# A change to a kernel

A Trainium2 kernel in Tile. Each change is traced through the code before it is run; then its result is given, and at the end why.

## The inputs

From the reference program:

~~~python
D_MODEL = 1024
BATCH = 1
SEQ = 256
DEPTH = 2
HEAD_DIM = 64
ROPE_THETA = 10000.0
NEG_INF = -1e30
BIG_SCORE = 1e30
LN_EPS = 1e-5
Q_BLOCK = 128
A_HEADS = 4
A_VDIM = 2 * HEAD_DIM
B_HEADS = 8
B_KV_HEADS = 2
IDX_HEADS = 4
IDX_DIM = 64
DSA_TOPK = 256
DSA_Q_CHUNK = 64
C_HEADS = 8
MOBA_BLOCK = 256
MOBA_TOPK = 3
MOBA_Q_CHUNK = 16
D_HEADS = 8
D_KV_HEADS = 2
NSA_CMP_LEN = 32
NSA_CMP_STRIDE = 16
NSA_SLC_BLOCK = 64
NSA_SLC_TOPK = 16
NSA_WINDOW = 512
NSA_PHI_HIDDEN = 256
NSA_Q_CHUNK = 32
F_DENSE = 2816
N_EXPERTS = 8
TOP_K = 2
F_EXPERT = 3584
MOE_BLOCK = 256
DN_ALPHA = (2 * DEPTH) ** 0.25
DN_BETA = (8 * DEPTH) ** -0.25
N_EVEN = (DEPTH + 1) // 2
N_ODD = DEPTH // 2
A_QK = A_HEADS * 2 * HEAD_DIM
A_V = A_HEADS * A_VDIM
B_Q = B_HEADS * HEAD_DIM
B_KV = B_KV_HEADS * HEAD_DIM
I_Q = IDX_HEADS * IDX_DIM
EVEN_SIZES = (A_QK, A_QK, A_V, B_Q, B_KV, B_KV, I_Q, IDX_DIM, IDX_HEADS)
P_EVEN = sum(EVEN_SIZES)
D_MIX_EVEN = A_V + B_Q
C_QKV = C_HEADS * HEAD_DIM
def setup_inputs(seed: int = 0) -> dict:
    key = jax.random.key(seed)
    keys = iter(jax.random.split(key, 32))
    def nrm(shape, scale):
        return jax.random.normal(next(keys), shape, F32) * scale
    d = D_MODEL
    return {
        'x': nrm((BATCH, SEQ, d), 1.0),
        'ev_w_in': nrm((N_EVEN, d, P_EVEN), d ** -0.5),
        'ev_w_out': nrm((N_EVEN, D_MIX_EVEN, d), D_MIX_EVEN ** -0.5 * DN_BETA),
        'dif_lambda': nrm((N_EVEN, 4, HEAD_DIM), 0.1),
        'dif_subln': 1.0 + nrm((N_EVEN, A_VDIM), 0.05),
        'ffd_w_gate': nrm((N_EVEN, d, F_DENSE), d ** -0.5),
        'ffd_w_up': nrm((N_EVEN, d, F_DENSE), d ** -0.5),
        'ffd_w_down': nrm((N_EVEN, F_DENSE, d), F_DENSE ** -0.5 * DN_BETA),
        'od_w_in': nrm((N_ODD, d, P_ODD), d ** -0.5),
        'od_w_out': nrm((N_ODD, D_MIX_ODD, d), D_MIX_ODD ** -0.5 * DN_BETA),
        'nsa_gate_b': nrm((N_ODD, D_HEADS * 3), 0.01),
        'nsa_pe': nrm((N_ODD, 2, NSA_CMP_LEN, HEAD_DIM), 0.1),
        'nsa_phi_w1': nrm((N_ODD, 2, NSA_CMP_LEN * HEAD_DIM, NSA_PHI_HIDDEN), (NSA_CMP_LEN * HEAD_DIM) ** -0.5),
        'nsa_phi_w2': nrm((N_ODD, 2, NSA_PHI_HIDDEN, HEAD_DIM), NSA_PHI_HIDDEN ** -0.5),
        'moe_w_router': nrm((N_ODD, d, N_EXPERTS), d ** -0.5),
        'moe_b_router': nrm((N_ODD, N_EXPERTS), 0.01),
        'moe_w_gate': nrm((N_ODD, N_EXPERTS, d, F_EXPERT), d ** -0.5),
        'moe_w_up': nrm((N_ODD, N_EXPERTS, d, F_EXPERT), d ** -0.5),
        'moe_w_down': nrm((N_ODD, N_EXPERTS, F_EXPERT, d), F_EXPERT ** -0.5 * DN_BETA),
        'ln_mix_g': 1.0 + nrm((DEPTH, d), 0.05),
        'ln_mix_b': nrm((DEPTH, d), 0.02),
        'ln_ffn_g': 1.0 + nrm((DEPTH, d), 0.05),
        'ln_ffn_b': nrm((DEPTH, d), 0.02),
    }
def setup_inputs(seed=0):
    import zlib
    import numpy as np
    out = dict(_drawn_inputs(seed))
    spreads = {}
    factors = {'dif_lambda': 8.0,
     'dif_subln': 4.201,
     'nsa_gate_b': 64.0,
     'nsa_pe': 6.195,
     'moe_b_router': 21.673}
    for name, (base, spread) in spreads.items():
        noise = np.random.default_rng([zlib.crc32(name.encode()), seed]).standard_normal(out[name].shape)
        drawn = base * np.exp(spread * noise) if base else spread * noise
        out[name] = jnp.asarray(drawn.astype(out[name].dtype))
    for name, factor in factors.items():
        out[name] = (out[name] * factor).astype(out[name].dtype)
    return out
~~~

## The kernel

This version passes the check below. Parts that the changes do not touch are left out, as marked.

~~~python
import math
from contextlib import ExitStack, contextmanager, nullcontext
import concourse.bass as bass
import concourse.tile as tile
from concourse import mybir
from concourse._compat import with_exitstack
F32 = mybir.dt.float32
F32R = mybir.dt.float32r
BF16 = mybir.dt.bfloat16
U32 = mybir.dt.uint32
I32 = mybir.dt.int32
AF = mybir.ActivationFunctionType
ALU = mybir.AluOpType
AX = mybir.AxisListType
P = 128
S = 256
D = 1024
NT = 2
KD = D // P
NEG = -1e30
GONE = -3e38
F_DENSE = 2816
NE = 8
F_EXP = 3584
EPS = 1e-5
ALPHA = 4 ** 0.25
LAM_INIT = 0.8 - 0.6 * math.exp(0.0)
TOPK = 64
NCMP = 15
TPG = 1
NRAW = 4
NSPLIT = 5
NRAW2 = 21
@with_exitstack
def hybrid_kernel(ctx, tc, x, ev_w_in, ev_w_out, dif_lambda, dif_subln, ffd_w_gate, ffd_w_up, ffd_w_down,
# ... lines 36 to 39 left out
    PSUM = bass.MemoryType.PSUM
    def mkpool(name, bufs=1, side="left", **kw):
        return tc.tile_pool(name=name, bufs=bufs, side=side, reuse_waits="tile", **kw)
    const = ctx.enter_context(mkpool("const"))
    wraw = ctx.enter_context(mkpool("wraw", NRAW))
    act = ctx.enter_context(mkpool("act"))
    wsplit = ctx.enter_context(mkpool("wsplit", NSPLIT))
    fctx = ctx.enter_context(ExitStack())
    split_pools = [wsplit] * NSPLIT
    nsplit = [0]
    NEXTRA = 2 * (8 - NSPLIT)
    @contextmanager
    def products_in_order():
        traced = nc.cur_bb.bb.instructions
        last = traced[-1]
        yield
        start = next(k for k in reversed(range(len(traced))) if traced[k] is last) + 1
        todo = [i for i in traced[start:] if i.engine == mybir.EngineType.PE]
        for a, b in zip(todo, todo[1:]):
            tc.add_manual_dep(b, a.name, mybir.DependencyInfo(mybir.DependencyClass.NoSync,
                                                              mybir.DependencyReason.DATA), reason="in order")
    @contextmanager
    def more_raw(name, n, first=0):
        with mkpool(name, n) as pool:
            raw_pools.append((pool, n))
            nraw[0] = first
            yield
            raw_pools.pop()
            nraw[0] = 0
    @contextmanager
    def more_split(name, side="left", first=0):
        with mkpool(name, 8 - NSPLIT, side) as pool:
            split_pools.extend([pool] * (8 - NSPLIT))
            nsplit[0] = first
            yield
            del split_pools[NSPLIT:]
            nsplit[0] = 0
    lnp = fctx.enter_context(mkpool("lnp"))
    fr = fctx.enter_context(mkpool("fr"))
    raw_pools = [(wraw, NRAW)]
    nraw = [0]
    xt = act.tile([P, NT, D], F32, tag="res", name="x0", bufs=2)
    rt = fr.tile([P, NT, 5, 32], F32, name="rt")
    colrow = const.tile([P, P], F32, name="colrow")
    nc.gpsimd.iota(colrow, pattern=[[1, P]], base=0, channel_multiplier=-1, allow_small_or_imprecise_dtypes=True)
    ident = const.tile([P, P], F32, name="ident")
    nc.vector.tensor_scalar(ident, colrow, 0.0, None, op0=ALU.is_equal)
    identb = const.tile([P, P], BF16, name="identb")
    nc.vector.tensor_copy(identb, ident)
    causalb = const.tile([P, P], BF16, name="causalb")
    nc.vector.tensor_scalar(causalb, colrow, 0.0, NEG, op0=ALU.is_gt, op1=ALU.mult)
    loads = []
    def raw_tile():
        n = nraw[0] % sum(b for _, b in raw_pools)
        nraw[0] += 1
        for pool, b in raw_pools:
            if n < b:
                return pool.tile([P, 1024], F32, tag="raw", name="raw")
            n -= b
    def load_raw(src, kt, n):
        raws = []
        step = max(1, min(kt, 1024 // n))
        for k0 in range(0, kt, step):
            kk = min(step, kt - k0)
            raw = raw_tile()
            rv = raw[:, :kk * n]
            ld = nc.sync.dma_start(rv.rearrange("p (k n) -> p k n", n=n),
                                   src[k0 * P:(k0 + kk) * P, :].rearrange("(k p) n -> p k n", p=P))
            loads.append(ld.ins)
            raws.append((rv, kk, n))
        return raws
    def behind(ins):
        return tc.issue_after(ins) if ins is not None else nullcontext()
    def split_w(raws, after=()):
        ps_ = []
        for i, (rv, kk, n) in enumerate(raws):
# ... lines 116 to 118 left out
            wh = pool.tile([P, 1024], F32R, tag="wh", name="wh")
            wl = pool.tile([P, 1024], F32R, tag="wl", name="wl")
            nc.scalar.copy(wh[:, :w], rv)
            with behind(after[i] if i < len(after) else None):
                nc.vector.tensor_tensor(wl[:, :w], rv, wh[:, :w].bitcast(F32), ALU.subtract)
            for k in range(0, w, n):
                ps_.append((wh[:, k:k + n], wl[:, k:k + n]))
        return ps_
    def load_w(src, kt, n, after=()):
        return split_w(load_raw(src, kt, n), after)
    def mm3(ps, pairs, first=True, last=True):
        n = len(pairs)
        for i, ((ah, al), (wh, wl)) in enumerate(pairs):
            nc.tensor.matmul(ps, ah, wh, start=first and i == 0, stop=False)
            nc.tensor.matmul(ps, ah, wl, start=False, stop=False)
            nc.tensor.matmul(ps, al, wh, start=False, stop=last and i == n - 1)
    lowed = []
    def split_psum(hi, lo, ps, scale=None):
        if scale is None:
            nc.scalar.copy(hi, ps)
            lowed.append(nc.vector.tensor_tensor(lo, ps, hi.bitcast(F32), ALU.subtract).ins)
        else:
            nc.scalar.activation(hi, ps, AF.Copy, scale=scale)
            nc.vector.scalar_tensor_tensor(lo, ps, scale, hi.bitcast(F32), op0=ALU.mult, op1=ALU.subtract)
    def transposed(pool, tag, src, hi, lo, n):
        for i0 in range(0, n, 4):
            m = min(4, n - i0)
            ps = pool.tile([P, 4, P], F32, tag=tag, name="tps")
            for i in range(m):
                nc.tensor.transpose(ps[:, i], src[:, (i0 + i) * P:(i0 + i + 1) * P], ident)
            split_psum(hi[:, i0:i0 + m], lo[:, i0:i0 + m], ps[:, :m])
    def parts_tiles():
        return [(fr.tile([P, KD, P], F32R, tag="xTh", name="xTh", bufs=3),
                 fr.tile([P, KD, P], F32R, tag="xTl", name="xTl", bufs=3)) for _ in range(NT)]
    def parts(tiles, k):
        return tiles[0][:, k], tiles[1][:, k]
    def x_parts(src):
        ts = (fr.tile([P, KD, P], F32R, tag="xTh", name="xTh", bufs=3),
              fr.tile([P, KD, P], F32R, tag="xTl", name="xTl", bufs=3))
        transposed(at, "sp", src, ts[0], ts[1], KD)
        return [parts(ts, k) for k in range(KD)]
    def rsqrt(pool, v, scale, eps, w):
        y = pool.tile([P, w], F32, tag="rsq_y", name="rsq_y", bufs=2)
        q = pool.tile([P, w], F32, tag="rsq_q", name="rsq_q", bufs=2)
        m = pool.tile([P, w], F32, tag="rsq_m", name="rsq_m", bufs=2)
        nc.vector.tensor_scalar(m, v, -0.5 * scale, -0.5 * eps, op0=ALU.mult, op1=ALU.add)
        nc.vector.tensor_scalar(q.bitcast(I32), m.bitcast(I32), 1, 2, op0=ALU.logical_shift_left,
                                op1=ALU.logical_shift_right)
        nc.vector.tensor_scalar(y.bitcast(I32), q.bitcast(I32), -1.0, float(0x5f3759df - 0x00400000),
                                op0=ALU.mult, op1=ALU.add)
        for _ in range(3):
            if w == 1:
                nc.vector.tensor_scalar(q, y, y, m, op0=ALU.mult, op1=ALU.mult)
                nc.vector.tensor_scalar(y, q, 1.5, y, op0=ALU.add, op1=ALU.mult)
            else:
                nc.vector.tensor_tensor(q, y, y, ALU.mult)
                nc.vector.tensor_tensor(q, q, m, ALU.mult)
                nc.vector.scalar_tensor_tensor(y, q, 1.5, y, op0=ALU.add, op1=ALU.mult)
        return y
    def ln_rows(l, i, q=nc.gpsimd, alloc=None):
        g, b = [alloc() if alloc else lnp.tile([P, D], F32, tag=n, name=n) for n in ("lng", "lnb")]
        gv, bv_ = ((ln_mix_g, ln_mix_b), (ln_ffn_g, ln_ffn_b))[i]
        q.dma_start(g, gv[l:l + 1, :].to_broadcast([P, D]))
        q.dma_start(b, bv_[l:l + 1, :].to_broadcast([P, D]))
        return g, b
    def layer_stats(z):
        st = act.tile([P, 2, 6], F32, tag="ln_st", name="ln_st", bufs=2)
        mv = act.tile([P, 2], F32, tag="ln_mv", name="ln_mv", bufs=2)
        for h in range(2):
            nc.vector.bn_stats(st[:, h], z[:, h * 512:(h + 1) * 512])
        nc.vector.bn_aggr(mv, st.rearrange("p a b -> p (a b)"))
        return mv[:, 0:1], rsqrt(act, mv[:, 1:2], 1.0, EPS, 1)
    normed = []
    def normalize(z, mu, r, g, b, y):
        cs = [slice(h * 512, (h + 1) * 512) for h in range(2)]
        for c in cs:
            nc.vector.scalar_tensor_tensor(y[:, c], z[:, c], mu, g[:, c], op0=ALU.subtract, op1=ALU.mult)
        for c in cs:
            last = nc.vector.scalar_tensor_tensor(y[:, c], y[:, c], r, b[:, c], op0=ALU.mult, op1=ALU.add)
        normed.append(last.ins)
    def layer_norm(z, g, b, y=None):
        mu, r = layer_stats(z)
        normalize(z, mu, r, g, b, z if y is None else y)
        return mu, r
    mm = fctx.enter_context(mkpool("mm", 2, space=PSUM))
    at = fctx.enter_context(mkpool("at", 2, space=PSUM))
    TAGS = ("sps", "ips", "hps", "dtps", "x3ps", "lg")
    def bank(shape=(P, 512), name="bk"):
        return at.tile(list(shape), F32, tag="sp" if name in TAGS else "at", name=name)
    def mbank(name, tag="mm"):
        return mm.tile([P, 512], F32, tag=tag, name=name)
# ... lines 210 to 223 left out
    def mixer_out(ws, mp_, res, y, t, order, z=None):
        z = y[:, t] if z is None else z
        ps = [mbank("mops", "mo") for _ in range(2)]
        for i in order:
            for c in range(2):
                mm3(ps[c], [(parts(mp_[t], k), ws[c][k]) for k in range(4 * i, 4 * i + 4)],
                    first=i == order[0], last=i == order[1])
        for c in range(2):
            cs = slice(c * 512, (c + 1) * 512)
            nc.vector.scalar_tensor_tensor(z[:, cs], res[:, t, cs], ALPHA, ps[c], op0=ALU.mult, op1=ALU.add)
        return layer_norm(z, *gb, y[:, t])
    def project(xp, src, n, consume, raws=None, after=()):
        w = split_w(raws or load_raw(src, KD, n), after)
        for t in range(NT):
            ps = mbank("mmps")
            mm3(ps[:, :n], list(zip(xp[t], w)))
            consume(t, ps)
    def rope(pool, ps, nh, t, dst, scaled=False, gqa=False):
# ... lines 242 to 245 left out
        a = pool.tile([P, 8, 2, 32], F32, tag="rope_a", name="rope_a", bufs=2)
        u = pool.tile([P, 8, 2, 32], F32, tag="rope_u", name="rope_u", bufs=2)
# ... lines 248 to 259 left out
    def evac(dst, src):
        flip[0] ^= 1
        if flip[0]:
            nc.scalar.copy(dst, src)
        else:
            nc.vector.tensor_copy(dst, src)
    def to_heads(dst, srcs, t):
        ps = bank((P, 4, P), "hps")
        for i, s in enumerate(srcs):
            nc.tensor.transpose(ps[:, i], s, ident)
        evac(dst[:, :, t * P:(t + 1) * P], ps[:, :len(srcs)])
    def to_blocks(dst, srcs, t):
        ps = bank((P, 4, P), "hps")
        for i, s in enumerate(srcs):
            nc.tensor.transpose(ps[:, i], s, ident)
        for half in range(2):
            r = slice(half * 64, half * 64 + 64)
            evac(dst[r, :, half, t * P:(t + 1) * P], ps[r, :len(srcs)])
    def blocks_tile(pool, n, name):
        b = pool.tile([P, n, 2, S], F32, name=name)
        nc.gpsimd.memset(b[0:64, :, 1], 0.0)
        nc.gpsimd.memset(b[64:128, :, 0], 0.0)
        return b
    def pairs_of(r):
        return [r[:, i * P:(i + 1) * P] for i in range(r.shape[-1] // P)]
    def softmax8(pool, qT, kb_, kslot, qt, maskb, sums):
        nk = (qt + 1) * P
        ns = 512 // (2 * nk)
        nm = pool.tile([P, 8], F32, tag="nm", name="nm", bufs=3)
        e = [pool.tile([P, 4, S], F32, tag="e", name="e", bufs=NE_) for _ in range(2)]
# ... lines 290 to 303 left out
    def scale8(e, f, nk):
        for i in range(8):
            ei = e[i // 4][:, i % 4, :nk]
            nc.vector.tensor_scalar(ei, ei, f[:, i:i + 1], None, op0=ALU.mult)
    def pv_T(pool, oT, e, qt, vsl, shared, first=True, last=True):
        for kb in range(qt + 1):
            for half in range(2):
# ... lines 311 to 313 left out
                pT = pool.tile([P, 4, P], F32, tag="pT", name="pT", bufs=3)
# ... lines 315 to 323 left out
    def weighted(pool, q, kb_, kslot, qt, maskb, gate_=None):
        sums = pool.tile([P, 8], F32, tag="sums", name="sums", bufs=3)
        e = softmax8(pool, q, kb_, kslot, qt, maskb, sums)
        rs = pool.tile([P, 8], F32, tag="rs", name="rs", bufs=3)
        nc.vector.reciprocal(rs, sums)
        if gate_ is not None:
            nc.vector.tensor_tensor(rs.rearrange("p (r g) -> p r g", g=2), rs.rearrange("p (r g) -> p r g", g=2),
                                    gate_, ALU.mult)
        scale8(e, rs, (qt + 1) * P)
        return e
    wr = const.tile([P, KD, NE], F32, name="wr")
    br = const.tile([P, NE], F32, name="br")
# ... lines 336 to 346 left out
    NE_ = 4
    bkB = blocks_tile(ap, 1, "bkB")
    bv = ap.tile([P, NT, P], F32, name="bv")
    iqT = ap.tile([P, 2, S], F32, name="iqT")
    ikB = blocks_tile(ap, 1, "ikB")
    iw = ap.tile([P, NT, 4], F32, name="iw")
    bqT = ap.tile([P, 4, S], F32, name="bqT")
    aqT = ap.tile([P, 4, S], F32, name="aqT")
    akB = blocks_tile(ap, 4, "akB")
    av = ap.tile([P, NT, 512], F32, name="av")
    roped = lambda: ap.tile([P, 512], F32, tag="roped", name="roped", bufs=2)
    def c_b(t, ps):
        r = roped()
        rope(ap, ps[:, 0:128], 2, t, r[:, 0:128])
        rope(ap, ps[:, 256:512], 4, t, r[:, 256:512])
        nc.scalar.copy(bv[:, t], ps[:, 128:256])
        to_blocks(bkB, [r[:, 0:128]], t)
        to_heads(iqT, [r[:, 256:384], r[:, 384:512]], t)
    def c_i(t, ps):
        r = roped()
        rope(ap, ps[:, 0:64], 1, t, r[:, 0:64])
        nc.vector.tensor_copy(r[:, 64:128], r[:, 0:64])
        nc.vector.tensor_copy(iw[:, t], ps[:, 64:68])
        to_blocks(ikB, [r[:, 0:128]], t)
    def c_rope(to, dst, scaled, gqa=False):
        def f(t, ps):
            r = roped()
            rope(ap, ps, 8, t, r, scaled, gqa)
            to(dst, pairs_of(r), t)
        return f
# ... lines 377 to 379 left out
    for qt in range(NT):
        nk = (qt + 1) * P
        rl = ap.tile([P, 4, S], F32, tag="e", name="rl", bufs=NE_)
# ... lines 383 to 389 left out
        sc = ap.tile([P, S], F32, tag="score", name="score", bufs=2)
# ... lines 391 to 395 left out
        m8 = ap.tile([P, 8], F32, tag="m8", name="m8", bufs=2)
        for _ in range(TOPK // 8):
            nc.vector.max(m8, sc[:, :nk])
            nc.vector.match_replace(sc[:, :nk], m8, sc[:, :nk], GONE)
        sb = ap.tile([P, nk], BF16, name=f"selb{qt}")
# ... lines 401 to 403 left out
    def dsa_probs(qt):
        return weighted(ap, bqT, bkB, lambda s: 0, qt, selb[qt])
    def dsa_out(qt, e):
        oT = mbank("oT", "mo").rearrange("p (s q) -> p s q", q=P)
        pv_T(ap, oT, e, qt, lambda g, kb: bv[:, kb, g * 64:g * 64 + 64], True)
        split_psum(mixp[qt][0][:, 4:8], mixp[qt][1][:, 4:8], oT)
    def diff_probs(qt):
        nk = (qt + 1) * P
        sums = ap.tile([P, 8], F32, tag="sums", name="sums", bufs=3)
        e = softmax8(ap, aqT, akB, lambda s: s, qt, causalb, sums)
        rs = ap.tile([P, 8], F32, tag="rs", name="rs", bufs=3)
        nc.vector.reciprocal(rs, sums)
        cf = ap.tile([P, 4], F32, tag="cf", name="cf", bufs=2)
        nc.vector.scalar_tensor_tensor(cf, sums[:, 0::2], nlam, rs[:, 1::2], op0=ALU.mult, op1=ALU.mult)
        w = ap.tile([P, 4, S], F32, tag="dw", name="dw", bufs=2)
# ... lines 419 to 423 left out
    def diff_out(qt, w, rs):
        o = mbank("ops", "mo").rearrange("p (s q) -> p s q", q=P)
        for kb in range(qt + 1):
# ... lines 427 to 429 left out
            pT = ap.tile([P, 4, P], F32, tag="pT", name="pT", bufs=3)
# ... lines 431 to 434 left out
        ms = ap.tile([P, 4], F32, tag="ms", name="ms", bufs=2)
        sq = ap.tile([P, 4, P], F32, tag="rope_a", name="sq", bufs=2)
# ... lines 437 to 439 left out
        rq = ap.tile([P, 4], F32, tag="rq", name="rq", bufs=2)
# ... lines 441 to 444 left out
        on = ap.tile([P, 4, P], F32, tag="rope_u", name="on", bufs=2)
# ... lines 446 to 450 left out
    x1 = act.tile([P, NT, D], F32, tag="res", name="x1", bufs=2)
# ... lines 452 to 455 left out
    lam4 = ap.tile([P, 4, 64], F32, name="lam4")
    subln = ap.tile([P, 1], F32, name="subln")
# ... lines 458 to 460 left out
    lamp = ap.tile([P, 2, 64], F32, name="lamp")
    nc.vector.tensor_tensor(lamp, lam4[:, 0::2], lam4[:, 1::2], ALU.mult)
    lams = ap.tile([P, 2], F32, name="lams")
    nc.vector.tensor_reduce(lams, lamp, axis=AX.X, op=ALU.add)
    nc.scalar.activation(lams, lams, AF.Exp)
    nlam = ap.tile([P, 1], F32, name="nlam")
# ... lines 467 to 487 left out
    x2 = act.tile([P, NT, D], F32, tag="res", name="x2", bufs=2)
    with more_split("splitf", "right", NSPLIT), mkpool("ffn") as fp, more_raw("rawf", NEXTRA):
        g, b = gb
        KF = F_DENSE // P
        x1p.append(x_parts(x1[:, 1]))
        hT = [(fp.tile([P, KF, P], F32R, name=f"hTh{t}"), fp.tile([P, KF, P], F32R, name=f"hTl{t}"))
              for t in range(NT)]
        for c0 in range(0, F_DENSE, 512):
# ... lines 496 to 499 left out
            for t in range(NT):
# ... lines 501 to 504 left out
                h = fp.tile([P, 512], F32, tag="h", name="h", bufs=2)
# ... lines 506 to 539 left out
    NE_ = 4
    w1 = od_w_in[0]
    dqT = lp.tile([P, 4, S], F32, tag="e", name="dqT", bufs=NE_)
    drT = ap.tile([P, 4, S], F32, name="drT")
    cqT = lp.tile([P, 4, S], F32, name="cqT")
    cv = lp.tile([P, NT, 512], F32, name="cv")
    ksB = blocks_tile(ap, 1, "ksB")
    kwB = blocks_tile(ap, 1, "kwB")
    kvc = ap.tile([P, NT, S], F32, name="kvc")
    vsw = ap.tile([P, NT, 2, P], F32, name="vsw")
    gate = ap.tile([P, NT, 24], F32, name="gate")
    ckB = blocks_tile(lp, 4, "ckB")
    gateb = ap.tile([P, 24], F32, name="gateb")
    nc.gpsimd.dma_start(gateb, nsa_gate_b[0:1].to_broadcast([P, 24]))
    pe32 = ap.tile([32, P], F32, name="pe32")
    nc.gpsimd.dma_start(pe32, nsa_pe[0].rearrange("z (j a) d -> (z j) (a d)", a=2))
    w2 = ap.tile([P, 2, 2, 64], F32, name="w2")
    for z in range(2):
        nc.gpsimd.dma_start(w2[:, z], nsa_phi_w2[0, z].rearrange("(m p) d -> p m d", p=P))
    def c_dq(t, ps):
        raw = roped()
        nc.scalar.activation(raw.rearrange("p (r g d) -> p g r d", g=2, r=4),
                             ps.rearrange("p (g r d) -> p g r d", g=2, r=4), AF.Copy, scale=0.125)
        r = roped()
        rope(ap, ps, 8, t, r, True, True)
        to_heads(dqT, pairs_of(raw), t)
        to_heads(drT, pairs_of(r), t)
    def c_kv(t, ps):
        nc.scalar.copy(kvc[:, t], ps[:, 0:256])
        nc.scalar.copy(vsw[:, t, 0], ps[:, 384:512])
        r = roped()
        rope(ap, ps[:, 256:384], 2, t, r[:, 0:128])
        to_blocks(ksB, [r[:, 0:128]], t)
    def c_w(t, ps):
        nc.scalar.copy(vsw[:, t, 1], ps[:, 128:256])
        r = roped()
        rope(ap, ps[:, 0:128], 2, t, r[:, 0:128])
        to_blocks(kwB, [r[:, 0:128]], t)
        g = gate[:, t]
        nc.vector.tensor_tensor(g, ps[:, 256:280], gateb, ALU.add)
        nc.vector.tensor_scalar(g, g, -80.0, None, op0=ALU.max)
        nc.scalar.activation(g, g, AF.Exp, scale=-1.0)
        nc.vector.tensor_scalar(g, g, 1.0, None, op0=ALU.add)
        nc.vector.reciprocal(g, g)
    selm = ap.tile([P, NT, 64], F32, name="selm")
    with tc.issue_after(turned):
# ... lines 586 to 589 left out
        peT = ap.tile([P, 32], F32, name="peT")
        nc.vector.tensor_copy(peT, pet)
        kcB = ap.tile([P, 2, 16], F32, name="kcB")
        nc.vector.memset(kcB, 0.0)
        vblk = ap.tile([P, 2, 4, 64], F32, name="vblk")
        bmask = ap.tile([P, 4], F32, name="bmask")
# ... lines 596 to 598 left out
        fold = ap.tile([P, 30], F32, name="fold")
# ... lines 600 to 603 left out
    def compress():
# ... lines 605 to 612 left out
        km = ap.tile([P, 2, 2, P], F32, tag="rope_u", name="km", bufs=2)
        nc.scalar.copy(km, kp)
        xr = lp.tile([P, 2, 16, 32], F32, tag="e", name="xr", bufs=NE_)
# ... lines 616 to 632 left out
        hs = ap.tile([P, 2, S], F32, tag="rope_u", name="cmp_hs", bufs=2)
# ... lines 634 to 637 left out
        hb_ = ap.tile([P, 4, 30], F32, tag="cmp_h", name="cmp_h", bufs=1)
        nc.vector.tensor_copy(hb_, ht[:, :, :30])
        u = ap.tile([P, 4, 30], F32, tag="cmp_u", name="cmp_u", bufs=1)
# ... lines 641 to 644 left out
        nc.scalar.activation(u, u, AF.Exp, scale=-2.0 * math.sqrt(2.0 / math.pi))
# ... lines 646 to 648 left out
        gr = lp.tile([P, 2, 2, 4, 32], F32, tag="e", name="gr", bufs=NE_)
# ... lines 650 to 668 left out
    cval = ap.tile([P, NT, NCMP], F32, name="cval")
    cneg = ap.tile([P, NT, NCMP], F32, name="cneg")
# ... lines 671 to 675 left out
    def gates(qt, br):
        return gate[:, qt].rearrange("p (g r b) -> p r g b", g=2, b=3)[:, :, :, br]
    def compressed():
# ... lines 679 to 683 left out
        ec = ap.tile([P, NT, 2, 4, 32], F32, name="ec")
# ... lines 685 to 689 left out
        mx = ap.tile([P, NT, 8], F32, name="mx")
# ... lines 691 to 700 left out
    def nsa_start(qt):
        oT = mbank("oT", "mo").rearrange("p (s q) -> p s q", q=P)
        for i, kb_ in ((0, ksB), (1, kwB)):
            e = weighted(lp, drT, kb_, lambda s: 0, qt, causalb, gates(qt, 1 + i))
            pv_T(lp, oT, e, qt, gv(i), True, first=i == 0, last=False)
        return oT
    def nsa_end(qt, oT):
        pcT = bank((P, 2, P), "pcT")
        for g in range(2):
            nc.tensor.transpose(pcT[:, g], ec[:, qt, g].rearrange("p a n -> p (a n)"), ident)
        pc = ap.tile([P, 2, P], F32, tag="pc", name="pc", bufs=1)
        evac(pc, pcT)
        for s_ in range(4):
            for g in range(2):
                nc.tensor.matmul(oT[g * 64:g * 64 + 64, s_], vblk[:, g, s_], pc[:, g],
                                 start=False, stop=True, skip_group_check=True)
        split_psum(mixp[qt][0][:, 4:8], mixp[qt][1][:, 4:8], oT)
    def moba(qt):
        e = weighted(lp, cqT, ckB, lambda s: s, qt, causalb)
        oT = mbank("oT", "mo").rearrange("p (s q) -> p s q", q=P)
        pv_T(lp, oT, e, qt, lambda h, kb: cv[:, kb, h * 64:h * 64 + 64], False)
        split_psum(mixp[qt][0][:, 0:4], mixp[qt][1][:, 0:4], oT)
    x3 = act.tile([P, NT, D], F32, tag="res", name="x3", bufs=2)
    iota8 = act.tile([P, NE], F32, name="iota8")
    nc.gpsimd.iota(iota8, pattern=[[1, NE]], base=0, channel_multiplier=0, allow_small_or_imprecise_dtypes=True)
    assign = act.tile([P, NT, NE], BF16, name="assign")
    weight = act.tile([P, NT, NE], F32, name="weight")
    posm = act.tile([P, NT, NE], F32, name="posm")
    before = act.tile([P, P], BF16, name="before")
    nc.vector.tensor_scalar(before, colrow, 0.0, None, op0=ALU.is_gt)
    ones = act.tile([P, P], BF16, name="ones")
    nc.vector.memset(ones, 1.0)
    gwr = act.tile([P, KD, NE], F32, name="gwr")
    s1 = act.tile([P, NE], F32, name="s1")
    s0 = act.tile([P, NE], F32, name="s0")
    def router_weights():
        ps = bank((P, 2, NE), "rsps")
        for i, row in enumerate(gb):
            for k0 in range(0, KD, 4):
# ... lines 740 to 742 left out
                rT = lp.tile([P, 4, P], F32, tag="pT", name="rowT", bufs=3)
# ... lines 744 to 751 left out
    def router(t, z, mu, r, xT):
# ... lines 753 to 760 left out
        L = act.tile([P, NE], F32, tag="L", name="L", bufs=2)
        mr = act.tile([P, 1], F32, tag="ln_mr", name="ln_mr", bufs=2)
        nc.vector.scalar_tensor_tensor(mr, mu, -1.0, r, op0=ALU.mult, op1=ALU.mult)
        nc.vector.scalar_tensor_tensor(L, s1, mr, s0, op0=ALU.mult, op1=ALU.add)
        nc.vector.scalar_tensor_tensor(L, lg, r, L, op0=ALU.mult, op1=ALU.add)
        m8 = act.tile([P, 8], F32, tag="rm8", name="rm8", bufs=2)
        i8 = act.tile([P, 8], U32, tag="ri8", name="ri8", bufs=2)
        nc.vector.max(m8, L)
        nc.vector.max_index(i8, m8, L)
        idx = act.tile([P, 2], F32, tag="ridx", name="ridx", bufs=2)
        nc.vector.tensor_copy(idx, i8[:, 0:2])
        o1 = act.tile([P, 2, NE], F32, tag="ro", name="ro", bufs=2)
# ... lines 773 to 779 left out
        w = act.tile([P, 2], F32, tag="rw", name="rw", bufs=2)
# ... lines 781 to 803 left out
    zs = [fr.tile([P, D], F32, tag=tag, name="z", bufs=3) for tag in ("xTh", "xTl")]
# ... lines 805 to 809 left out
    router(0, zs[0], *mu_r, lp.tile([P, KD, P], F32, tag="e", name="zT", bufs=NE_))
# ... lines 811 to 817 left out
    gu = ctx.enter_context(mkpool("gu", 4, space=PSUM))
    yp = ctx.enter_context(mkpool("yp", 2, space=PSUM))
    tr = ctx.enter_context(mkpool("tr", 2, space=PSUM))
    mp = ctx.enter_context(mkpool("moe"))
    def trb(shape, name):
        return tr.tile(list(shape), F32, tag="tr", name=name)
    rbank = trb
    iota = mp.tile([P, P], F32, name="iota")
    nc.gpsimd.iota(iota, pattern=[[1, P]], base=0, channel_multiplier=0, allow_small_or_imprecise_dtypes=True)
    xh = act.tile([P, NT, D], F32R, tag="res", name="x3h", bufs=2)
    xl = mp.tile([P, NT, D], F32R, name="x3l")
    total = router(1, zs[1], *mu_r, mp.tile([P, KD, P], F32, tag="xeh", name="zT", bufs=2))
    for t in range(NT):
        nc.tensor.matmul(total, ones, assign[:, t], start=t == 0, stop=t == NT - 1)
    NS = NE - 1
    key = mp.tile([P, NE], F32, name="key")
    nc.vector.scalar_tensor_tensor(key, total, 8.0, iota8, op0=ALU.mult, op1=ALU.add)
    onehot = mp.tile([P, NS, NS], F32, name="onehot")
    rank = mp.tile([P, NS], F32, name="rank")
# ... lines 837 to 841 left out
    def by_rank(name, src, n):
        tmp = mp.tile([P, NT, NS, NS], F32, tag="bytmp", name="bytmp", bufs=1)
        dst = mp.tile([P, n, NS], F32, name=name)
        nc.vector.tensor_tensor(tmp[:, :n], src[:, :, None, :].to_broadcast([P, n, NS, NS]),
                                onehot[:, None].to_broadcast([P, n, NS, NS]), ALU.mult)
        nc.vector.tensor_reduce(dst, tmp[:, :n], axis=AX.X, op=ALU.add)
        return dst
# ... lines 849 to 852 left out
    idxi = mp.tile([P, NS], I32, name="idxi")
    nc.vector.tensor_copy(idxi, idxr[:, 0])
    SMALL = 64
    ORDER = (None, 0, 3, 1, 4, 2, 5, 6)
    FEW = (None, 3, 4, 5, 6)
    MORE = [(r, SMALL if r in FEW else P) for r in ORDER] + [(None, SMALL + P)]
    over = mp.tile([P, len(MORE) + 1], F32, name="over")
    for i, (r, base) in enumerate(MORE):
        nc.vector.tensor_scalar(over[:, i + 1:i + 2], total[:, 0:1] if r is None else countr[:, 0, r:r + 1],
                                float(-base), 0.0, op0=ALU.add, op1=ALU.max)
    nc.vector.tensor_reduce(over[:, 0:1], over[:, 1:], axis=AX.X, op=ALU.max)
    overi = mp.tile([P, len(MORE) + 1], I32, name="overi")
    nc.vector.tensor_scalar(overi, over, 0.49, None, op0=ALU.add)
    acc = x3
    def columns(r):
        return (posm[:, :, 0:1], weight[:, :, 0:1]) if r is None else (posr[:, :, r:r + 1], weightr[:, :, r:r + 1])
    def dispatch(rs):
        n = len(rs)
        d = mp.tile([P, NT, 2, P], F32R, tag="d", name="d", bufs=1)
        for t in range(NT):
            for i, (r, base) in enumerate(rs):
                nc.vector.tensor_scalar(d[:, t, i], iota, float(base - 4096), columns(r)[0][:, t],
                                        op0=ALU.add, op1=ALU.is_equal)
        xe = []
        for src, nm in ((xh, "xeh"), (xl, "xel")):
            dst = [mp.tile([P, KD, P], F32R, tag=nm, name=nm, bufs=2) for _ in range(n)]
            for k0 in range(0, KD, 2):
                ps = trb((P, 2, n, P), "xeps")
                for k in range(2):
                    for t in range(NT):
                        nc.tensor.matmul(ps[:, k], src[:, t, (k0 + k) * P:(k0 + k + 1) * P], d[:, t, :n],
                                         start=t == 0, stop=t == NT - 1)
                for i in range(n):
                    evac(dst[i][:, k0:k0 + 2], ps[:, :, i])
            xe.append(dst)
        ps = trb((P, 4, P), "dps")
        for i in range(n):
            for t in range(NT):
                nc.tensor.transpose(ps[:, 2 * i + t], d[:, t, i].bitcast(F32), ident)
        gp = trb((P, 2), "gp")
        for i, (r, base) in enumerate(rs):
            for t in range(NT):
                nc.tensor.matmul(gp[:, i:i + 1], d[:, t, i].bitcast(F32), columns(r)[1][:, t],
                                 start=t == 0, stop=t == NT - 1)
        gs = mp.tile([P, 2], F32, tag="gs", name="gs", bufs=3)
        nc.vector.tensor_copy(gs[:, :n], gp[:, :n])
        res = {}
        for i, r in enumerate(rs):
            dT = mp.tile([P, NT, P], F32R, tag="dT", name="dT", bufs=4)
            evac(dT, ps[:, 2 * i:2 * i + 2])
            res[r] = ([(xe[0][i][:, k], xe[1][i][:, k]) for k in range(KD)], gs[:, i:i + 1], dT)
        return res
    def dispatch_small(r, first):
        d = mp.tile([P, NT, P], F32 if first else F32R, tag="d", name="d_s", bufs=1)
        for t in range(NT):
            for h in range(2):
                last = nc.vector.tensor_scalar(d[:, t, h * SMALL:(h + 1) * SMALL], iota[:, 0:SMALL], -4096.0,
                                               columns(r)[0][:, t], op0=ALU.add, op1=ALU.is_equal)
        marks["d"] = last.ins
        xs = mp.tile([P, KD, SMALL], F32, tag="xs", name="xs", bufs=2)
        srcs = (x3,) if first else (xh, xl)
        for k0 in range(0, KD, 4):
            ps = trb((P, 4, SMALL), "xeps")
            for k in range(4):
                for t in range(NT):
                    for j, src in enumerate(srcs):
                        nc.tensor.matmul(ps[:, k], src[:, t, (k0 + k) * P:(k0 + k + 1) * P], d[:, t, 0:SMALL],
                                         start=t == 0 and j == 0, stop=t == NT - 1 and j == len(srcs) - 1)
            evac(xs[:, k0:k0 + 4], ps)
        gp = trb((P, 1), "gp")
        for t in range(NT):
            nc.tensor.matmul(gp, d[:, t].bitcast(F32), columns(r)[1][:, t], start=t == 0, stop=t == NT - 1)
        gs = mp.tile([P, 2], F32, tag="gs", name="gs", bufs=3)
        nc.vector.tensor_copy(gs[:, 0:1], gp)
        ps = trb((P, NT, P), "dps")
        for t in range(NT):
            nc.tensor.transpose(ps[:, t], d[:, t].bitcast(F32), ident)
        dT = mp.tile([P, NT, P], F32R, tag="dT", name="dT", bufs=4)
        evac(dT, ps)
        return {(r, 0): (xs, gs[:, 0:1], dT)}
    CHUNKS = [(c, min(1024, F_EXP - c)) for c in range(0, F_EXP, 1024)]
    def weights_of(e):
        ws = (moe_w_gate, moe_w_up, moe_w_down)
        if isinstance(e, int):
            return [w[0, e] for w in ws]
        return [w[0, bass.ds(e, 1)].rearrange("o d f -> (o d) f") for w in ws]
    def halves(w, n):
        return [w[:, j:j + 512] for j in range(0, n, 512)]
    def whole(raws):
        return [rv[:, k:k + n] for rv, kk, n in raws for k in range(0, kk * n, n)]
    def hbuf(name):
        return mp.tile([P, 512], F32, tag="h", name=name, bufs=2)
    def gate_up(ws, c0, n, xe, mid):
        raws = [load_raw(w[:, c0:c0 + n], KD, n) for w in ws[:2]]
        banks = []
        for i, nm in enumerate(("pg", "pu")):
            ps = [gu.tile([P, 512], F32, tag="gu", name=nm) for _ in range(n // 512)]
# ... lines 950 to 965 left out
    def gate_up_small(ws, c0, n, xs, mid):
        step = max(1, 1024 // n)
        ps = [gu.tile([P, 512], F32, tag="gu", name="pgu") for _ in range(n // 512)]
# ... lines 969 to 985 left out
    def turn(hs):
        ts = []
        for h in hs:
            hh = mp.tile([P, 4, P], F32R, tag="hTh", name="hTh", bufs=2)
            hl = mp.tile([P, 4, P], F32R, tag="hTl", name="hTl", bufs=2)
            transposed(tr, "tr", h, hh, hl, 4)
            ts += [(hh[:, k], hl[:, k]) for k in range(4)]
        return ts
    def turn_small(hs):
        ts = []
        for h in hs:
            ps = trb((P, 4, SMALL), "tps")
            for k in range(4):
                nc.tensor.transpose(ps[:, k], h[:SMALL, k * P:(k + 1) * P], ident[:SMALL, :SMALL])
            hT = mp.tile([P, 4, SMALL], F32, tag="hTh", name="hT_s", bufs=2)
            evac(hT, ps)
            ts += [hT[:, k] for k in range(4)]
        return ts
    def down(ws, c0, n, ts, ys):
        raws = load_raw(ws[2][c0:c0 + n, :], n // P, D)
        for k, raw in enumerate(raws):
            (wh, wl), = split_w([raw])
            for y, h_, l_ in zip(ys, halves(wh, D), halves(wl, D)):
                mm3(y, [(ts[k], (h_, l_))], first=c0 == 0 and k == 0, last=c0 + n == F_EXP and k == n // P - 1)
    def down_small(ws, c0, n, ts, ys):
        wd = whole(load_raw(ws[2][c0:c0 + n, :], n // P, D))
        for k, w in enumerate(wd):
            for i in range(2):
                nc.tensor.matmul(ys[0][i * SMALL:(i + 1) * SMALL], ts[k], w[:, i * 512:(i + 1) * 512],
                                 start=c0 == 0 and k == 0, stop=c0 + n == F_EXP and k == n // P - 1)
    def split_y(y, gs):
        yh = mp.tile([P, 512], F32R, tag="hTh", name="yh", bufs=2)
        yl = mp.tile([P, 512], F32R, tag="hTl", name="yl", bufs=2)
        nc.scalar.activation(yh, y, AF.Copy, scale=gs)
        nc.vector.scalar_tensor_tensor(yl, y, gs, yh.bitcast(F32), op0=ALU.mult, op1=ALU.subtract)
        return yh, yl
    def combine(ys, gs, dT, first):
        for c in range(2):
            cs = slice(c * 512, (c + 1) * 512)
            rows = slice(0, P)
            if len(ys) == 2:
                yh, yl = split_y(ys[c], gs)
            else:
                rows = slice(c * SMALL, (c + 1) * SMALL)
                if c == 0:
                    yh, yl = split_y(ys[0], gs)
            for t in range(NT):
                ps = trb((P, 512), "cps")
                nc.tensor.matmul(ps, dT[rows, t], yh[rows], start=True, stop=False)
                nc.tensor.matmul(ps, dT[rows, t], yl[rows], start=False, stop=True)
                if first:
                    nc.vector.scalar_tensor_tensor(acc[:, t, cs], x3[:, t, cs], ALPHA, ps, op0=ALU.mult, op1=ALU.add)
                else:
                    nc.vector.tensor_tensor(acc[:, t, cs], acc[:, t, cs], ps, ALU.add)
    def experts(runs, groups, small, disp):
        turns, pend = [], []
        def mid():
            while turns:
                turns.pop(0)()
        for p, (r, base) in enumerate(runs):
            e = 0 if r is None else nc.values_load(idxi[0:1, r:r + 1], engines=(mybir.EngineType.SP,),
                                                   min_val=1, max_val=NE - 1)
            ws = weights_of(e)
            sm = r in small
            xe, gs, dT = disp.pop((r, base))
            ys = [yp.tile([P, 512], F32, tag="y", name="y") for _ in range(1 if sm else 2)]
            for i, (c0, n) in enumerate(CHUNKS):
                hs = (gate_up_small if sm else gate_up)(ws, c0, n, xe, mid)
                for f in pend:
                    f()
                ts = []
                turns.append(lambda ts=ts, hs=hs, sm=sm: ts.extend((turn_small if sm else turn)(hs)))
                pend = [lambda ws=ws, c0=c0, n=n, ts=ts, ys=ys, sm=sm: (down_small if sm else down)(ws, c0, n, ts, ys)]
                if i == 1:
                    for q in groups.get(p, ()):
                        if runs[q[0]][0] in small:
                            disp.update(dispatch_small(runs[q[0]][0], False))
                        else:
                            disp.update(dispatch([runs[n_] for n_ in q]))
            pend.append(lambda ys=ys, gs=gs, dT=dT, p=p: turns.append(
                lambda: combine(ys, gs, dT, p == 0 and bool(small))))
        mid()
        for f in pend:
            f()
        mid()
    disp = dispatch_small(None, True)
    for t in range(NT):
        with tc.issue_after(marks["zT"]):
            nc.scalar.copy(xh[:, t], x3[:, t])
        with tc.issue_after(marks["d"]):
            nc.vector.tensor_tensor(xl[:, t], x3[:, t], xh[:, t].bitcast(F32), ALU.subtract)
    with products_in_order():
        experts([(r, 0) for r in ORDER], {0: ((1, 3),), 1: ((2,),), 3: ((4,),), 4: ((5,),), 5: ((6,),), 6: ((7,),)}, FEW, disp)
    def tokens_over(i):
        return nc.values_load(overi[0:1, i:i + 1], min_val=0, max_val=S)
    with tc.If(tokens_over(0) > 0):
        for i, run in enumerate(MORE):
            with tc.If(tokens_over(i + 1) > 0):
                experts([run], {}, (), dispatch([run]))
    g, b = ln_rows(1, 1, nc.sync, raw_tile)
    for t in (1, 0):
        z = acc[:, t]
        mu, r = layer_stats(z)
        cs = [slice(h * 512, (h + 1) * 512) for h in range(2)]
        if t == 0:
            normalize(z, mu, r, g, b, z)
        else:
            mr = act.tile([P, 1], F32, tag="ln_mr", name="ln_mr", bufs=2)
            nc.vector.scalar_tensor_tensor(mr, mu, -1.0, r, op0=ALU.mult, op1=ALU.mult)
            for c, eng in zip(cs, (nc.gpsimd, nc.vector)):
                nc.scalar.activation(z[:, c], z[:, c], AF.Identity, bias=mr, scale=r)
                eng.tensor_tensor(z[:, c], z[:, c], g[:, c], ALU.mult)
                eng.tensor_tensor(z[:, c], z[:, c], b[:, c], ALU.add)
        for c in cs:
            nc.sync.dma_start(out[0, t * P:(t + 1) * P, c], z[:, c])
_INS = ['x', 'ev_w_in', 'ev_w_out', 'dif_lambda', 'dif_subln', 'ffd_w_gate', 'ffd_w_up', 'ffd_w_down',
# ... lines 1102 to 1104 left out
_OUTS = [((1, S, D), 'float32')]
def _rope_table():
    import numpy as np
    inv = np.float32(10000.0) ** (-np.arange(0, 64, 2, dtype=np.float32) / np.float32(64))
    ang = np.arange(S, dtype=np.float32)[:, None] * inv[None, :].astype(np.float32)
    c, s = np.cos(ang).astype(np.float32), np.sin(ang).astype(np.float32)
    f = np.float32(0.125)
    return np.ascontiguousarray(np.stack([c, s, -s, c * f, s * f], axis=1))
def kernel(**inputs):
# ... lines 1114 to 1117 left out
    from concourse.bass_utils import run_bass_kernel_spmd as _run
    nc = _bacc.Bacc("TRN2", target_bir_lowering=False, num_devices=1)
    arrays, args = {}, []
    for name in _INS + ['rope_table']:
        a = _rope_table() if name == 'rope_table' else _np.ascontiguousarray(inputs[name])
        arrays[f"in_{name}_dram"] = a
        args.append(nc.dram_tensor(f"in_{name}_dram", a.shape, _mybir.dt.from_np(a.dtype), kind="ExternalInput").ap())
    for i, (shape, dtype) in enumerate(_OUTS):
        dt = _mybir.dt.from_np(_np.dtype(dtype))
        args.append(nc.dram_tensor(f"out_{i}_dram", shape, dt, kind="ExternalOutput").ap())
    with _tile.TileContext(nc, schedule_with_timeline_sim=True) as tc:
        hybrid_kernel(tc, *args)
    r = _run(nc, [arrays], core_ids=[0])
    return r.results[0]["out_0_dram"]
~~~

## The check

Each version is built for the chip and then run in the instruction-level simulator with its race detector on. The run must end, and the outputs must be finite and agree with the reference within bounds. A version can fail by a data race, a semaphore race, a deadlock, NaN or inf, wrong values, a read of memory that it has not written, or a refusal by the build. The simulator fills memory that was never written with NaN and refuses most reads of bytes that still belong to an earlier tile. Tile gives a tile its slot at its first write; tiles of one tag take their slots in the order in which the code first writes them, while other ready work may be reordered; a deadlock over slots is found when the kernel is built.

## Change 1, to the kernel above

~~~diff
--- before.py
+++ after.py
@@ -80,13 +80,13 @@
     nraw = [0]
     xt = act.tile([P, NT, D], F32, tag="res", name="x0", bufs=2)
     rt = fr.tile([P, NT, 5, 32], F32, name="rt")
-    colrow = const.tile([P, P], F32, name="colrow")
+    colrow = fr.tile([P, P], F32, name="colrow")
     nc.gpsimd.iota(colrow, pattern=[[1, P]], base=0, channel_multiplier=-1, allow_small_or_imprecise_dtypes=True)
     ident = const.tile([P, P], F32, name="ident")
     nc.vector.tensor_scalar(ident, colrow, 0.0, None, op0=ALU.is_equal)
-    identb = const.tile([P, P], BF16, name="identb")
+    identb = fr.tile([P, P], BF16, name="identb")
     nc.vector.tensor_copy(identb, ident)
-    causalb = const.tile([P, P], BF16, name="causalb")
+    causalb = fr.tile([P, P], BF16, name="causalb")
     nc.vector.tensor_scalar(causalb, colrow, 0.0, NEG, op0=ALU.is_gt, op1=ALU.mult)
     loads = []
     def raw_tile():
@@ -864,6 +864,8 @@
     overi = mp.tile([P, len(MORE) + 1], I32, name="overi")
     nc.vector.tensor_scalar(overi, over, 0.49, None, op0=ALU.add)
     acc = x3
+    identr = mp.tile([P, P], F32R, name="identr")
+    nc.vector.tensor_copy(identr, ident)
     def columns(r):
         return (posm[:, :, 0:1], weight[:, :, 0:1]) if r is None else (posr[:, :, r:r + 1], weightr[:, :, r:r + 1])
     def dispatch(rs):
@@ -1037,7 +1039,26 @@
                     nc.vector.scalar_tensor_tensor(acc[:, t, cs], x3[:, t, cs], ALPHA, ps, op0=ALU.mult, op1=ALU.add)
                 else:
                     nc.vector.tensor_tensor(acc[:, t, cs], acc[:, t, cs], ps, ALU.add)
-    def experts(runs, groups, small, disp):
+    def residual():
+        zs = []
+        for t in range(NT):
+            ah = wsplit.tile([P, D], F32R, tag="wh", name="ah")
+            al = wsplit.tile([P, D], F32R, tag="wl", name="al")
+            nc.scalar.copy(ah, acc[:, t])
+            nc.vector.tensor_tensor(al, acc[:, t], ah.bitcast(F32), ALU.subtract)
+            zs.append([gu.tile([P, 512], F32, tag="gu", name="zps") for _ in range(2)])
+            for part in (ah, al):
+                for c in range(2):
+                    nc.tensor.matmul(zs[t][c], identr, part[:, c * 512:(c + 1) * 512], start=part is ah, stop=False)
+        return zs
+    def combine_last(zs, ys, gs, dT):
+        yh, yl = split_y(ys[0], gs)
+        for part in (yh, yl):
+            for t in (1, 0):
+                for c in range(2):
+                    rows = slice(c * SMALL, (c + 1) * SMALL)
+                    nc.tensor.matmul(zs[t][c], dT[rows, t], part[rows], start=False, stop=part is yl)
+    def experts(runs, groups, small, disp, last=False):
         turns, pend = [], []
         def mid():
             while turns:
@@ -1058,46 +1079,64 @@
                 pend = [lambda ws=ws, c0=c0, n=n, ts=ts, ys=ys, sm=sm: (down_small if sm else down)(ws, c0, n, ts, ys)]
                 if i == 1:
                     for q in groups.get(p, ()):
-                        if runs[q[0]][0] in small:
-                            disp.update(dispatch_small(runs[q[0]][0], False))
+                        if q[0][0] in small:
+                            disp.update(dispatch_small(q[0][0], False))
                         else:
-                            disp.update(dispatch([runs[n_] for n_ in q]))
-            pend.append(lambda ys=ys, gs=gs, dT=dT, p=p: turns.append(
-                lambda: combine(ys, gs, dT, p == 0 and bool(small))))
+                            disp.update(dispatch(q))
+            if not last:
+                pend.append(lambda ys=ys, gs=gs, dT=dT, r=r: turns.append(
+                    lambda: combine(ys, gs, dT, r is None and bool(small))))
         mid()
+        zs = residual() if last else None
         for f in pend:
             f()
         mid()
+        if last:
+            combine_last(zs, ys, gs, dT)
+        return zs
     disp = dispatch_small(None, True)
     for t in range(NT):
         with tc.issue_after(marks["zT"]):
             nc.scalar.copy(xh[:, t], x3[:, t])
         with tc.issue_after(marks["d"]):
             nc.vector.tensor_tensor(xl[:, t], x3[:, t], xh[:, t].bitcast(F32), ALU.subtract)
+    runs = [(r, 0) for r in ORDER]
     with products_in_order():
-        experts([(r, 0) for r in ORDER], {0: ((1, 3),), 1: ((2,),), 3: ((4,),), 4: ((5,),), 5: ((6,),), 6: ((7,),)}, FEW, disp)
+        experts(runs[:-1], {0: ((runs[1], runs[3]),), 1: (runs[2:3],), 3: (runs[4:5],), 4: (runs[5:6],), 5: (runs[6:7],),
+                            6: (runs[7:],)}, FEW, disp)
     def tokens_over(i):
         return nc.values_load(overi[0:1, i:i + 1], min_val=0, max_val=S)
     with tc.If(tokens_over(0) > 0):
         for i, run in enumerate(MORE):
             with tc.If(tokens_over(i + 1) > 0):
                 experts([run], {}, (), dispatch([run]))
+    with products_in_order():
+        zs = experts(runs[-1:], {}, FEW, disp, True)
     g, b = ln_rows(1, 1, nc.sync, raw_tile)
+    st = mp.tile([P, NT, 2, 6], F32, name="last_st")
+    mv = mp.tile([P, NT, 2], F32, name="last_mv")
     for t in (1, 0):
-        z = acc[:, t]
-        mu, r = layer_stats(z)
-        cs = [slice(h * 512, (h + 1) * 512) for h in range(2)]
-        if t == 0:
-            normalize(z, mu, r, g, b, z)
-        else:
-            mr = act.tile([P, 1], F32, tag="ln_mr", name="ln_mr", bufs=2)
-            nc.vector.scalar_tensor_tensor(mr, mu, -1.0, r, op0=ALU.mult, op1=ALU.mult)
-            for c, eng in zip(cs, (nc.gpsimd, nc.vector)):
-                nc.scalar.activation(z[:, c], z[:, c], AF.Identity, bias=mr, scale=r)
-                eng.tensor_tensor(z[:, c], z[:, c], g[:, c], ALU.mult)
-                eng.tensor_tensor(z[:, c], z[:, c], b[:, c], ALU.add)
-        for c in cs:
-            nc.sync.dma_start(out[0, t * P:(t + 1) * P, c], z[:, c])
+        for c in range(2):
+            nc.vector.bn_stats(st[:, t, c], zs[t][c])
+        nc.vector.bn_aggr(mv[:, t], st[:, t].rearrange("p a b -> p (a b)"))
+    r = rsqrt(mp, mv[:, :, 1], 1.0, EPS, NT)
+    mr = mp.tile([P, 1], F32, name="last_mr")
+    nc.vector.scalar_tensor_tensor(mr, mv[:, 1, 0:1], -1.0, r[:, 1:2], op0=ALU.mult, op1=ALU.mult)
+    cs = [slice(c * 512, (c + 1) * 512) for c in range(2)]
+    for c in range(2):
+        nc.scalar.activation(acc[:, 1, cs[c]], zs[1][c], AF.Identity, bias=mr, scale=r[:, 1:2])
+    for c in range(2):
+        nc.vector.scalar_tensor_tensor(acc[:, 0, cs[c]], zs[0][c], mv[:, 0, 0:1], g[:, cs[c]],
+                                       op0=ALU.subtract, op1=ALU.mult)
+    for c in range(2):
+        z = acc[:, 1, cs[c]]
+        nc.vector.tensor_tensor(z, z, g[:, cs[c]], ALU.mult)
+        nc.vector.tensor_tensor(z, z, b[:, cs[c]], ALU.add)
+        nc.sync.dma_start(out[0, P:2 * P, cs[c]], z)
+    for c in range(2):
+        z = acc[:, 0, cs[c]]
+        nc.vector.scalar_tensor_tensor(z, z, r[:, 0:1], b[:, cs[c]], op0=ALU.mult, op1=ALU.add)
+        nc.sync.dma_start(out[0, 0:P, cs[c]], z)
 _INS = ['x', 'ev_w_in', 'ev_w_out', 'dif_lambda', 'dif_subln', 'ffd_w_gate', 'ffd_w_up', 'ffd_w_down',
         'od_w_in', 'od_w_out', 'nsa_gate_b', 'nsa_pe', 'nsa_phi_w1', 'nsa_phi_w2',
         'moe_w_router', 'moe_b_router', 'moe_w_gate', 'moe_w_up', 'moe_w_down',
~~~

### Trace

1. The diff, hunk by hunk.
 - Hunk 1: `colrow`, `identb` and `causalb` move from `const` to `fr`; `ident` stays in `const`.
 - Hunk 2: adds `identr` [P,P] F32R in `mp`, copied from `ident`.
 - Hunk 3: adds `residual` (`wsplit` tags "wh"/"wl", PSUM tag "gu") and `combine_last` (tags "hTh"/"hTl", banks of `zs`); `experts` gains `last`.
 - Hunk 4: groups become tuples or slices of runs. The last run leaves the first `experts` call and executes after the `tc.If`, under a second `products_in_order()`. The final layer norm reads PSUM, with new `mp` tiles `last_st`, `last_mv`, `last_mr` and tags rsq_*.

2. Lifetime of the moved constants. `fr` is entered before `rt = fr.tile(...)`, so the pool exists when `colrow` is allocated. It belongs to `fctx`, and its closing lies in unprinted lines before `gu` is made. Is any of the three read afterwards? `before` reads `colrow` and is an `act` tile written ahead of that. The late printed users take `ident` or the separate `mp` `iota`. The unprinted lines of `router`, the rank code and `softmax8` cannot be inspected. No printed line reads a moved constant after the close.

3. Space. Early phases: `const` loses 512 + 256 + 256 = 1024 bytes per partition and `fr` gains them, both live, so the sum is unchanged. MoE phase: `fr` is gone and `const` is 1024 smaller. `mp` gains 512 (`identr`), 96 (`last_st`), 16 (`last_mv`), 4 (`last_mr`), and six rsq tiles of 8. With each small tile padded to 32 bytes that is 512 + 96 + 32 + 32 + 192 = 864. The phase shrinks by 160 bytes, so no refusal comes from space.

4. Group indices. `ORDER` = (None,0,3,1,4,2,5,6). Group 0 is (runs[1], runs[3]) = ((0,0),(1,0)); `q[0][0]` is 0, not in `FEW`, so `dispatch(q)` returns both keys. Group 1 is [(3,0)], small. Group 3 is [(4,0)], small. Group 4 is [(2,0)], large. Group 5 is [(5,0)], small. Group 6 is [(6,0)], small, made at p=6, which is the last of the seven runs. The second call pops (6,0), which is present in `disp`. Every key is filled before its pop.

5. Can tiles held across the If block its slots? Run 6 holds one "xs" (of 2), one "gs" (of 3) and one "dT" (of 4). The If bodies use `small=()` and `dispatch([run])`, taking one "gs" and one "dT" per run and releasing them when that run's combine ends; "xs" is untouched. "d" has one slot, and `d_s` for run 6 has its last read in the transposes of `dispatch_small`, before the If. Two "gs" slots and three "dT" slots stay free, which is enough for one run at a time.

6. The last run by hand. Chunks are 0, 1024, 2048 (n=1024) and 3072 (n=512). Each trip runs the previous `down_small`; `groups` is empty. After the loop `mid()` runs the turn of chunk 3, filling its `ts`. Then `residual()` asks for four "gu" banks of four; all earlier pgu tiles have been consumed into `hs`, and those readers do not need `zs`. Then `pend` runs the last `down_small` with `stop` true (3072 + 512 = 3584, k = 3). With `last` no combine is appended, so the second `mid()` is empty. `combine_last` then reads finished `ys[0]`. With PE order fixed, residual matmuls wait only on ScalarE/VectorE work that precedes them. No cycle appears.

7. wsplit slots. `residual` takes two "wh" and two "wl" of five, size 1024 × 4 bytes like the others. Run 6 is small and uses raw tiles, and earlier splits have all been read by matmuls issued earlier. The slots come free.

8. PSUM accumulation. For each `zs[t][c]`: `ah` has `start=True`, `al` false, then yh and yl false with `stop` on yl. Each tile is its own bank, so the start flag, which the Trainium skill's PSUM page says clears bits over the bank and quadrants written, does not disturb another open group. The ys group sits in the `yp` banks. The output covers 128 partitions in all matmuls, so the bits match.

9. Row tiles in one bank. `zs[t][1]` receives K=128 from `identr` and then K=64 at partitions 64..127. Could these collide as different row tiles? The same page warns of different row tiles of one tiling mode; within one bank the two K=64 products use the same rows, and the full-array product uses all rows. The TensorE page states matmuls start and complete in program order, and down_small and a dependent `split_y` lie between. The collision does not arise.

10. Values. Sum = acc split in two F32R parts times identity, plus gs-scaled y routed by dT, which is what `combine` added. The rows `c*SMALL` match the old slices. Overflow runs add into `acc` before `residual` reads it, and `r is None and bool(small)` keeps them from reinitialising. Addition order alone changes.

11. Layer norm operands. `bn_stats` reads 512 fp32 from one bank, a single PSUM input. `mv[:, :, 1]` is [P,2] and `rsqrt` with w=2 takes the tensor branch: q = y·y·m, y = (q+1.5)·y, matching the scalar form. `mr` = -mu·r for t=1; activation gives (z-mu)·r, then g and b. For t=0: (z-mu)·g, then ·r + b. The STT has PSUM in0 and SBUF g, one PSUM tensor, legal. `acc` is overwritten after `residual` read it, an order the tile dependencies keep, and ScalarE and VectorE reads of a `zs` bank are serialised by the bank tracker. `g` and `b` arrive by DMA into raw tiles before use.

12. F32R operands. `identr`, `ah`, `al`, `yh`, `yl` and `dT` are all written as F32R by copies or ALU outputs, so both matmul operands agree in dtype.

13. The second `products_in_order()` evaluates `last = traced[-1]` right after the outer If closes. Is that list nonempty there? If the builder starts a fresh empty block, indexing would raise. The Trainium skill does not say, and no printed line shows it. It stays the main unknown; no failure is shown.

14. Weighing: no printed line gives a race, a cycle, a wrong value or a space refusal. The riskiest new access is the PSUM accumulation of `combine_last` onto `residual`'s four banks, closed by `start=part is ah` and `stop=part is yl` with PE order fixed. The residual doubts are the block indexing after the If and late unseen uses of the moved constants. The forecast is a pass.

Verdict before the run: it passes the check (chance of passing: 70 in 100).

### Result

The version deadlocked.

~~~text
DeadlockException: Deadlock detected!
Tile gs_10219 (needed by I-10144, BassTileConditionalBlock from kernel.py::1109) is waiting for a slot of tag 'gs' (without tag= or offset=, a tile's tag is its name) of pool 'moe' (bufs=3); only 1 of that tag's slots is held (by gs_9880), but this control-flow block can't start until as many are free as its body uses.
If the tiles on a line above must be live at the same time, raise bufs= for their tag or give some of them another tag.
  line 1167, in kernel: with _tile.TileContext(nc, schedule_with_timeline_sim=True) as tc:
~~~

## Trying a fix

The message puts one held `gs` slot, `gs_9880`, against a conditional block, `I-10144`, that cannot start; `gs_10219` is the tile it waits for. Group 6, `6: (runs[7:],)`, makes the last run's `gs` and `dT` before `tc.If(tokens_over(0) > 0)`, but the change moved their reader `combine_last` behind it. The outer body holds nine `dispatch([run])` calls, one per entry of `MORE`. Nine `gs` against `bufs=3` likely make the block ask for all three slots, and the holder can release only afterwards. Nine `dT` against `bufs=4` repeat the slip. This repair leaves both tags free at the block's start. Dispatching the last run after the block does so for both without memory; separate tags would add about 1 KiB per partition.

~~~diff
--- before.py
+++ after.py
@@ -1103,6 +1103,6 @@
     runs = [(r, 0) for r in ORDER]
     with products_in_order():
-        experts(runs[:-1], {0: ((runs[1], runs[3]),), 1: (runs[2:3],), 3: (runs[4:5],), 4: (runs[5:6],), 5: (runs[6:7],),
-                            6: (runs[7:],)}, FEW, disp)
+        experts(runs[:-1], {0: ((runs[1], runs[3]),), 1: (runs[2:3],), 3: (runs[4:5],), 4: (runs[5:6],), 5: (runs[6:7],)},
+                FEW, disp)
     def tokens_over(i):
         return nc.values_load(overi[0:1, i:i + 1], min_val=0, max_val=S)
@@ -1112,5 +1112,5 @@
                 experts([run], {}, (), dispatch([run]))
     with products_in_order():
-        zs = experts(runs[-1:], {}, FEW, disp, True)
+        zs = experts(runs[-1:], {}, FEW, dispatch_small(runs[-1][0], False), True)
     g, b = ln_rows(1, 1, nc.sync, raw_tile)
     st = mp.tile([P, NT, 2, 6], F32, name="last_st")
~~~

After run 5's combine no `gs`, `dT` or `xs` tile outlives the first call, so the outer block can have every slot. The late dispatch returns key (6, 0), which the second call pops, and reads `xh`, `xl`, `posr` and `weightr`, all still live. No tile is added, so space stands. Tracing already got past `traced[-1]`. What remains is a fault hidden behind the deadlock, in the four `zs` banks or the final normalisation; a pass is likelier. Chance of passing: 82 in 100.

The patched version passed the check.

The pass confirms that with run 6 dispatched behind the outer `tc.If` the scheduler finds an order, and that `residual`, `combine_last` and the new norm give values within the check's bounds in the simulator; the patched version was not run on a chip. It cures the fault, and adds no tile. Given up is the overlap of that dispatch with the run before it. That `dT` alone would block was not tested.

## Why change 1 failed

The rule comes from the message: a control-flow block starts only when as many slots of a tag are free as its body uses, so one holder can stop it although each inner run needs a single slot. In the passing kernel all eight runs, combines included, came before the outer `tc.If`, and no `gs` or `dT` was live across it.

On a chip. The build stops while the instructions are being ordered, so no program exists and nothing reaches a chip.

The trace in hindsight. Step 5 went wrong: "Two "gs" slots and three "dT" slots stay free, which is enough for one run at a time." It visited the right tags and the right live tiles, but assumed that slots are taken and released run by run inside the `If`, while the outer block starts as a unit. Run 6's reader moved behind the block while its writer stayed in front was the printed sign. "No cycle appears" in step 6 falls with it, since the order across the `If` was not followed there. Step 14 repeats the error where it says that no printed line gives a cycle: the writer before the `If` and the reader behind it are printed.

Step 13's doubt is closed by the first run: the exception arises at the `TileContext` line, in scheduling, so tracing got past `last = traced[-1]`. The 864 bytes of step 3 recount correctly, and the patched version, which keeps the new residual path, bears out steps 8, 11 and 12 in the simulator. Step 10 ends too strongly with "Addition order alone changes": `acc` is now also split into two F32R parts, which the old `combine` did not do. The run shows only that the result stays within the bounds.

To carry over. When a tile is written before a `tc.If` and last read behind it, and the body uses none of its tag's tiles from before the block, count the tag's slots that the whole block body uses, up to `bufs`, and require that many to be free beside the tile held across it.
